# Two-layer decoder step: adaLN modulation, attention and pooling mixer, gated FFNs

A Trainium2 kernel in Tile, and a series of changes to it. Each change is traced through the code, then its result is given.

The kernel streams weight tiles over the sync queue; ScalarE copies each half into a float32r high part, VectorE subtracts to get the low part, and TensorE sums three products per block in PSUM. Each of two layers runs an FFN, a mixer of 36 projected chunks with attention and pooling, and a second FFN. Apart from the first two blocks of layer 0, which come from `ada0`, the adaLN weights arrive as quarters: `Filler.load` fetches one, `ada_use` multiplies four of them into one `pa`, and `ada_finish` writes the result to `mods`. Generators such as `qk_norm`, `sample` and `prompt` are interleaved with the weight stream by `Clock`, which only estimates time while the instructions are written out. Slots, data order and semaphores come from Tile, according to which instruction writes and reads each tile.

## The inputs

The reference program's inputs, by name, type and shape:

~~~text
x_prompt: float32 [1, 256, 1024]
x_sample: float32 [8, 1, 1024]
cache_k_g0: float32 [2, 8, 128, 4, 64]
cache_v_g0: float32 [2, 8, 128, 4, 64]
cache_k_g1: float32 [2, 8, 256, 4, 64]
cache_v_g1: float32 [2, 8, 256, 4, 64]
cache_k_g2: float32 [2, 8, 256, 4, 64]
cache_v_g2: float32 [2, 8, 256, 4, 64]
state_pool: float32 [2, 8, 15, 256]
c_prompt: float32 [1, 1024]
c_sample: float32 [8, 1024]
w_ada: float32 [2, 1024, 9216]
b_ada: float32 [2, 9216]
norm_g: float32 [2, 3, 1024]
ffn_w1: float32 [2, 2, 1024, 5632]
ffn_w2: float32 [2, 2, 2816, 1024]
w_in: float32 [2, 1024, 4608]
q_norm_g: float32 [2, 64]
k_norm_g: float32 [2, 64]
w_oa: float32 [2, 768, 1024]
pool_w: float32 [2, 4, 64, 64]
pool_scale: float32 [2, 256]
w_op: float32 [2, 256, 1024]
w_out: float32 [2, 1024, 1024]
~~~

## The kernel

This version passes the check below. Parts that the changes do not touch are left out, as marked.

~~~python
import heapq
from contextlib import ExitStack
import concourse.bass as bass
import concourse.tile as tile
from concourse import mybir
from concourse._compat import with_exitstack
F32 = mybir.dt.float32
F32R = mybir.dt.float32r
I32 = mybir.dt.int32
AF = mybir.ActivationFunctionType
OP = mybir.AluOpType
AX = mybir.AxisListType
PSUM = bass.MemoryType.PSUM
P = 128
D = 1024
KC = 8
FF = 2816
FC = 22
NP = 256
NS = 8
NT = NP + NS
DEPTH = 2
EPS = 1e-6
SEGS = ((0, 32), (32, 16), (48, 4))
PIECES = (([(0, 0, 13)], 0, 13), ([(0, 0, 13)], 13, 13), ([(0, 0, 6), (1, 6, 7)], 26, 13),
          ([(1, 0, 9), (2, 9, 4)], 39, 13))
ADA_BUFS = 7
ADA_LOAD = (set(range(4, 26)) | {36, 40, 52, 53, 54, 55, 56, 57, 60, 61, 62, 63, 64, 77, 79, 81, 83, 85, 87, 89},
            {2, 3, 4, 5, 6, 7, 14, 16, 18, 20, 22, 24, 26, 36, 40, 52, 53, 54, 55, 56, 57})
ADA_USE = ({10: 5, 15: 5, 20: 5, 66: 5}, {10: 6})
ADA_MIX = 2
ADA_SPAN = (5,)
FIRST = ((0, 2), (2, 4), (4, 6), (6, 8))
FIRST_LOADS = (("a", 0), ("w", 0), ("a", 1), ("w", 1), ("a", 2), ("w", 2), ("a", 3), ("w", 3))
FIRST_ORDER = (("warm", 28), ("use", 0, 1), ("warm", 3), ("rms",), ("high", 0), ("high", 1), ("norm", 0), ("low", 0),
               ("low", 2), ("warm", 12), ("use", 1, 1), ("mm", 0, 0), ("low", 1), ("low", 3), ("use", 1, 0), ("high", 2),
               ("norm", 1), ("low", 4), ("high", 3), ("low", 6), ("warm", 8), ("mm", 1, 0), ("use", 2, 1), ("mm", 0, 1),
               ("mm", 1, 1), ("low", 5), ("low", 7), ("use", 2, 0), ("norm", 2), ("warm", 6), ("mm", 2, 0), ("mm", 2, 1),
# ... lines 39 to 41 left out
SLOPES = [2.0 ** (-8.0 * h / 12) for h in range(1, 13)]
C_DIST = 0
C_BO = C_DIST + 256 + 384
C_CNT = C_BO + 36
C_I2 = C_CNT + 2 * 16
C_FM = C_I2 + 64
C_G = C_FM + 2
C_PM = C_G + 16
C_BLK = C_PM + 2
C_NEG = C_BLK + 128
C_SB = C_NEG + 128
C_IW = C_SB + 55
C_LM = C_IW + 2
C_N = C_LM + 1
F_ID = 0
F_C = F_ID + 128
F_N = F_C + KC * 32
R_B = 0
R_G = R_B + DEPTH * 72
R_QG = R_G + DEPTH * 24
R_KG = R_QG + DEPTH
R_PS = R_KG + DEPTH
R_N = R_PS + DEPTH * 2
class Clock:
    LATENCY = 0.35
    def __init__(self):
        self.t, self.n, self.tasks = 0.0, 0, []
        self.free_at = {}
    def free(self, what):
        while self.free_at.get(what, 0.0) > self.t:
            yield min(self.free_at[what] - self.t, 0.3)
    def hold(self, what, eng=None):
        self.free_at[what] = eng.t + self.LATENCY if eng else 1e9
    def spawn(self, gen, delay=0.0):
        self.n += 1
        heapq.heappush(self.tasks, (self.t + delay, self.n, gen))
    def run(self, until):
        while self.tasks and self.tasks[0][0] <= until:
            _, n, gen = heapq.heappop(self.tasks)
            d = next(gen, None)
            if d is not None:
                heapq.heappush(self.tasks, (self.t + d, n, gen))
    def tick(self, dt):
        self.t += dt
        self.run(self.t)
    def drain(self):
        while self.tasks:
            self.t = max(self.t, self.tasks[0][0])
            self.run(self.t)
class Engine:
    def __init__(self, eng, clock, fixed, each):
        self.eng, self.clock, self.fixed, self.each, self.t = eng, clock, fixed, each, 0.0
    def __getattr__(self, name):
        f = getattr(self.eng, name)
        def emit(*a, **k):
            n = 1
            for d in (a[1] if name == "tensor_reduce" else a[0]).shape[1:]:
                n *= d
            self.t = max(self.t, self.clock.t + 0.2) + self.fixed + self.each * n
            return f(*a, **k)
        return emit
    def done(self):
        return max(0.0, self.t - self.clock.t) + Clock.LATENCY
class Weights:
    RAW, HI, LO = 3, 4, 4
    def __init__(self, nc, act, vec, src, raw_pool, hi_pool, lo_pool, on_tile):
        self.nc, self.A, self.V = nc, act, vec
        self.rp, self.hp, self.lp = raw_pool, hi_pool, lo_pool
        self.on_tile, self.bufs = on_tile, self.HI
        self.src, self.n = src, src.shape[0]
        self.raw, self.hi, self.lo = {}, {}, {}
        self.loaded = self.high = self.low = self.seen = 0
    def load_to(self, n):
        while self.loaded < min(n, self.n):
            t = self.rp.tile([P, 16 * 128], F32, name="wraw")
            self.nc.sync.dma_start(t, self.src[self.loaded])
            self.raw[self.loaded] = t
            self.loaded += 1
    def half(self, i):
        return self.raw[i // 2][:, (i % 2) * 1024:(i % 2) * 1024 + 1024]
    def high_to(self, n):
        while self.high < min(n, 2 * self.n):
            i = self.high
            self.load_to(i // 2 + 1)
            self.hi[i] = self.hp.tile([P, 1024], F32R, name="whi", bufs=self.bufs)
            self.A.copy(self.hi[i], self.half(i))
            self.high += 1
    def low_one(self, n):
        j, c = n // 2, n % 2 * 512
        if j not in self.lo:
            self.lo[j] = self.lp.tile([P, 1024], F32R, name="wlo", bufs=self.bufs)
        self.V.tensor_tensor(self.lo[j][:, c:c + 512], self.half(j)[:, c:c + 512],
                                     self.hi[j][:, c:c + 512].bitcast(F32), op=OP.subtract)
    def low_to(self, n):
        while self.low < min(n, 4 * self.n):
            i, c = self.low // 2, self.low % 2 * 512
            self.high_to(i + 1)
            if c == 0:
                self.lo[i] = self.lp.tile([P, 1024], F32R, name="wlo", bufs=self.bufs)
            self.V.tensor_tensor(self.lo[i][:, c:c + 512], self.half(i)[:, c:c + 512],
                                         self.hi[i][:, c:c + 512].bitcast(F32), op=OP.subtract)
            self.low += 1
    def get(self, b, ahead=True):
        t, i = b // 16, b // 8
        if ahead:
            while self.seen <= t:
                self.on_tile(self.seen)
                self.seen += 1
            self.high_to(i + self.HI)
            self.low_to(b // 4 + 2 * self.LO - 2)
            self.load_to(t + self.RAW)
        c = (b % 8) * 128
        return self.hi[i][:, c:c + 128], self.lo[i][:, c:c + 128]
@with_exitstack
def decoder_step_kernel(ctx: ExitStack, tc: tile.TileContext, wts, ada0, ada, xin, first_in, consts_in, sel_in,
# ... lines 157 to 159 left out
    pool = lambda name, bufs, **kw: ctx.enter_context(tc.tile_pool(name=name, bufs=bufs, **kw))
# ... lines 161 to 175 left out
    V = Engine(nc.vector, clock, 0.07, 1.04e-3)
    A = Engine(nc.scalar, clock, 0.15, 0.86e-3)
    G = Engine(nc.gpsimd, clock, 0.15, 2.2e-3)
    fc = cst.tile([P, F_N], F32, name="fc")
    nc.scalar.dma_start(fc, first_in)
    par = cst.tile([P, R_N], F32, name="par")
    nc.sync.dma_start(par, params_in)
    x = cst.tile([P, KC, NT], F32, name="x")
    cc = cst.tile([P, C_N], F32, name="cc")
    hs = cst.tile([P, 12, P], F32R, name="hs")
    ident = fc[:, F_ID:F_ID + 128]
    ones_d = cst.tile([P, P], F32, name="ones_d")
# ... lines 188 to 190 left out
    qg8 = cst.tile([P, DEPTH], F32, name="qg8")
    cst1 = ones_d[:, 0:1]
    acc = cst.tile([P, 288], F32, name="acc")
    G.memset(acc[:, NT:288], 1.0)
    mods = [modp.tile([P, 9, KC, 9], F32, name="mods") for _ in range(DEPTH)]
# ... lines 196 to 198 left out
    def ada_use(n):
        done = []
        for _ in range(min(n, len(ada_raw))):
            (l, k, q), t = ada_raw.pop(0)
            if q == 0:
                if l * 9 + k - 2 in ADA_SPAN:
                    ada_acc["pa"] = ps_ada.tile([P, 256], F32, name="pa")
                else:
                    ada_acc["pa"] = ps_sc.tile([P, 256], F32, name="pa", tag="sc")
            pa = ada_acc["pa"]
            for r in range(2):
                for c in range(4):
                    nc.tensor.matmul(pa[32 * c:32 * c + 32], sc_t[:, 2 * q + r], t[:, r, c],
                                     start=(q + r == 0), stop=(q == 3 and r == 1), tile_position=(0, 32 * c))
            clock.t += 0.93
            if q == 3:
                done.append((l, k, 0, KC, pa))
        return done
    def ada_group(n):
        done = ada_use(n)
        yield 1.0
        for d in done:
            ada_finish(*d)
    def ada_steps(l, k, m0, m1, pa):
        n = m1 - m0
        tt = sml.tile([P, KC, 32], F32, name="tt", bufs=1)
# ... lines 225 to 234 left out
        elif k % 3 == 2:
            V.tensor_scalar(dst, dst, 0.5, None, op0=OP.mult)
    def ada_finish(*args):
        for _ in ada_steps(*args):
            pass
    class Filler:
        def __init__(self, pool_, n):
            self.pool, self.n, self.done = pool_, n, []
            now["fill"] = self
        def load(self):
            if not ada_order:
                return
            a = ada_order.pop(0)
            if -self.n % ADA_BUFS < 2 or self.n > ADA_BUFS and not self.pool:
                t = adap.tile([P, 2, 4, 256], F32, name="araw", bufs=2)
            else:
                t = self.pool.tile([P, 2, 4, 256], F32, name="araw", tag="ax", bufs=ADA_BUFS - 2)
            self.n -= 1
            l, k, q = a
            nc.sync.dma_start(t, ada[(l * 9 + k) * 4 + q - 8].rearrange("p (k c n) -> p k c n", k=2, c=4))
            ada_raw.append((a, t))
        def use(self, n):
            self.done += ada_use(n)
        def finish(self):
            while self.done:
                ada_finish(*self.done.pop(0))
    now = {}
    copies = []
    for kv in range(2):
        copies.append((og0[kv], cg0[kv]))
        for src, dst in ((cg1, og1), (cg2, og2)):
            for i in range(4):
                copies.append((dst[kv, :, 2 * i:2 * i + 2], src[kv, :, 2 * i:2 * i + 2]))
    copies.append((opool, cpool))
    COPY_AT = ({77, 79, 81}, {25, 27, 29} | set(range(60, 92, 2)))
    def on_tile(t):
        l, u = divmod(t, wts.shape[0] // DEPTH)
        if u in ADA_LOAD[l] and "fill" in now:
            for _ in range(2 if (l, u) == (0, 53) else 1):
                now["fill"].load()
        if u in ADA_USE[l]:
            clock.spawn(ada_group(ADA_USE[l][u]), 2.5)
        if t == 4:
            nc.sync.dma_start(cc, consts_in)
            w = W.raw[t]
            G.tensor_copy(sml.tile([P, 1], F32, name="tab"), w[:, 0:1])
            nc.gpsimd.dma_start(hs, sel_in)
        if u in COPY_AT[l] and copies:
            o, i = copies.pop(0)
            nc.sync.dma_start(o, i)
    W = Weights(nc, A, V, wts, rawp, hip, lop, on_tile)
    def rsqrt(v, y, t, a, side=iter(())):
        V.tensor_scalar(t, v.bitcast(I32), 1, None, op0=OP.logical_shift_right)
        next(side, None)
        V.tensor_scalar(y.bitcast(I32), t, -1.0, 1595932665.0, op0=OP.mult, op1=OP.add)
        next(side, None)
        V.scalar_tensor_tensor(a, y, -0.703952253, y, op0=OP.mult, op1=OP.mult)
        next(side, None)
        V.tensor_tensor(a, a, v, op=OP.mult)
        next(side, None)
        V.scalar_tensor_tensor(y, a, 0.703952253 * 2.38924456, y, op0=OP.add, op1=OP.mult)
        next(side, None)
        V.tensor_tensor(a, y, y, op=OP.mult)
        next(side, None)
        V.tensor_tensor(a, a, v, op=OP.mult)
        next(side, None)
        V.scalar_tensor_tensor(a, a, -10.0 / 3.0, a, op0=OP.add, op1=OP.mult)
        next(side, None)
        V.scalar_tensor_tensor(y, a, 5.0, y, op0=OP.add, op1=OP.mult)
    def sumsq(m):
        if m == 0:
            A.activation(acc[:, 0:NT], x[:, 0], AF.Square)
            return
        sq = sml.tile([P, NT], F32, name="sq", bufs=4)
        A.activation(sq, x[:, m], AF.Square)
        yield 0.0 if m == KC - 1 else A.done()
        V.scalar_tensor_tensor(acc[:, 0:NT], acc[:, 0:NT], EPS * D / P if m == KC - 1 else 0.0, sq,
                                       op0=OP.add, op1=OP.add)
    def rms(side=iter(())):
        ps = ps_oo.tile([P, 288], F32, name="oo")
        nc.tensor.matmul(ps, ones_d, acc, start=True, stop=True)
        vt = sml.tile([P, 9, 32], F32, name="vt", bufs=1)
        next(side, None)
        V.transpose(vt.rearrange("p b r -> p (b r)"), ps)
        return vt
    def rms_rows(vt, side=iter(())):
        y = sml.tile([P, 9], F32, name="ny")
        rsqrt(vt[:, :, 0], y, sml.tile([P, 9], I32, name="nt"), sml.tile([P, 9], F32, name="na"), side)
        rb = sml.tile([P, 9, 32], F32, name="rb", bufs=1)
        rb = rb.rearrange("p b r -> p (b r)")
        V.transpose(rb, y.unsqueeze(2).to_broadcast([P, 9, 32]))
        return rb
    def h_samples(l, i, m0, m1):
        md = mods[l]
        n = m1 - m0
        hs = sml.tile([P, KC, NS], F32, name="hs")[:, 0:n]
# ... lines 331 to 340 left out
    def h_scale(l, i, m, rb, t):
        V.scalar_tensor_tensor(t, x[:, m, 0:NP], mods[l][:, 3 * i + 1, m, 0:1], rb[:, 0:NP],
                                       op0=OP.mult, op1=OP.mult)
    def h_shift(l, i, m, hi, t):
        A.activation(hi[:, m, 0:NP], t, AF.Identity, bias=mods[l][:, 3 * i, m, 0:1])
    def h_low(l, i, m, hi, lo, t):
        V.scalar_tensor_tensor(lo[:, m, 0:NP], t, mods[l][:, 3 * i, m, 0:1],
                                       hi[:, m, 0:NP].bitcast(F32), op0=OP.add, op1=OP.subtract)
    def new_h():
        return hp.tile([P, KC, NT], F32R, name="h_hi"), hp.tile([P, KC, NT], F32R, name="h_lo")
    def norm_mod(l, i, fill):
        fill.use(2)
        smp = h_samples(l, i, 0, KC)
        def before():
            if fill.done:
                yield from ada_steps(*fill.done.pop(0))
            yield
            next(smp)
# ... lines 359 to 361 left out
        ht = adap.tile([P, KC, NP], F32, name="ht", tag="araw", bufs=2)
# ... lines 363 to 377 left out
    def block(ps, b, ah, first, ahead=True):
        wh, wl = W.get(b, ahead)
        nc.tensor.matmul(ps, wh, ah, start=first, stop=False)
        nc.tensor.matmul(ps, wl, ah, start=False, stop=False)
        return wh
    def mm(ps, b, ops):
        n = len(ops)
        for k, (ah, al) in enumerate(ops):
            wh = block(ps, b + k, ah, k == 0)
            nc.tensor.matmul(ps, wh, al, start=False, stop=(k == n - 1))
            clock.tick(0.363)
        return b + n
    def mm_late(chunks, ops):
        n = len(ops)
        held = []
        for k, (ah, al) in enumerate(ops):
            for ps, b in chunks:
                held.append((k, ps, block(ps, b + k, ah, k == 0), al))
        for k, ps, wh, al in held:
            nc.tensor.matmul(ps, wh, al, start=False, stop=(k == n - 1))
        clock.tick(0.363 * n * len(chunks))
        return chunks[-1][1] + n
    def act_table(f):
        t = sml.tile([P, 1], F32, name="tab")
        A.activation(t, cst1, f)
    def acc_tile():
        return ps_mm.tile([P, NT], F32, name="mm")
    def residual(l, k, m, ps):
        g = mods[l][:, k, m]
        t = sml.tile([P, NS], F32, name="rs")
        V.scalar_tensor_tensor(x[:, m, 0:NP], ps[:, 0:NP], g[:, 0:1], x[:, m, 0:NP],
                                       op0=OP.mult, op1=OP.add)
        V.tensor_tensor(t, ps[:, NP:NT], g[:, 1:9], op=OP.mult)
        V.tensor_tensor(x[:, m, NP:NT], x[:, m, NP:NT], t, op=OP.add)
        if not (l == DEPTH - 1 and k == 8):
            clock.spawn(sumsq(m), 0.0 if m == KC - 1 else 0.8)
            clock.run(clock.t)
    def ffn(l, i, b, h, nxt):
        hh, hl = h
        with tc.tile_pool(name="ffn", bufs=1) as fp:
            ah = fp.tile([P, FC, NT], F32R, name="ah")
            al = fp.tile([P, FC, NT], F32R, name="al")
# ... lines 420 to 428 left out
            def gated(c, pg, pu, s, a):
                A.activation(s, pg, AF.Silu)
                V.tensor_tensor(a, s, pu, op=OP.mult)
                yield min(V.done(), 2.7)
                A.copy(ah[:, c], a)
                yield min(A.done(), 2.7)
                V.tensor_tensor(al[:, c], a, ah[:, c].bitcast(F32), op=OP.subtract)
            for c in range(FC):
                if c < len(ready):
                    pg, pu = ready[c]
                else:
                    pg, pu = acc_tile(), acc_tile()
                if c < len(ready):
                    pass
                elif c == 0:
                    b = mm_late([(pg, b), (pu, b + KC)], ops)
                else:
                    b = mm(pg, b, ops)
                    b = mm(pu, b, ops)
                s = fp.tile([P, NT], F32, name="fsi", tag="ft", bufs=5)
                a = fp.tile([P, NT], F32, name="fa", tag="ft", bufs=5)
# ... lines 450 to 452 left out
            for m in range(KC):
                py = acc_tile()
                b = mm(py, b, ops)
                residual(l, 3 * i + 2, m, py)
                if not nxt:
                    nc.sync.dma_start(yout[:, m], x[:, m])
            if nxt:
                h = norm_mod(*nxt, fill)
        return b, h
    def mixer(l, b, h):
        hh, hl = h
        mp = ctx.enter_context(ExitStack())
        mp_ = mp.enter_context(tc.tile_pool(name="mix", bufs=1))
        ax = ExitStack()
        at = ax.enter_context(tc.tile_pool(name="att", bufs=1))
        hops = [(hh[:, k], hl[:, k]) for k in range(KC)]
        fill = Filler(None, ADA_MIX + ADA_BUFS)
        tg = mp_.tile([P, 16, NT], F32, name="tg")
        oh = mp_.tile([P, 6, NT], F32R, name="oh")
        ol = mp_.tile([P, 6, NT], F32R, name="ol")
        ph = mp_.tile([P, 2, NT], F32R, name="ph")
        pl = mp_.tile([P, 2, NT], F32R, name="pl")
        rows = at.tile([P, 14, NT], F32, name="rows")
        qn = tg[:, 10:16]
        n16 = 16 + NP
        sqkv = at.tile([P, 9, 64], F32, name="sqkv")
        yq = at.tile([P, NT], F32, name="yq", tag="z")
        def kv_load(src, i):
            _, s0, n = PIECES[i]
            t = at.tile([P, n * 64], F32, name="kv", bufs=3)
            nc.gpsimd.dma_start(t, src[l, :, s0 * 64:(s0 + n) * 64])
            return t
        def qk_chunk(j, ps, ss):
            dst = qn[:, j] if j < 6 else rows[:, j - 6]
            g = qg8[:, l:l + 1] if j < 6 else par[:, R_KG + l:R_KG + l + 1]
            sq = sml.tile([P, NT], F32, name="sq", bufs=4)
            A.activation(sq, ps, AF.Square)
            A.activation(dst, ps, AF.Copy, scale=g)
            st["sq"].append(sq)
            if j % 4 < 3:
                return
            yield A.done()
            i = j // 4
            for c in range(4):
                nc.tensor.matmul(ss[32 * c:32 * c + 32], cc[:, C_BO + 4 - 2 * i:C_BO + 36 - 2 * i], st["sq"].pop(0),
                                 start=(i == 0), stop=(i == 2), tile_position=(0, 32 * c))
            clock.t += 0.5
            if j == 11:
                clock.spawn(qk_norm(ss))
        def qk_norm(ss):
            vt = at.tile([P, 2, NT], F32, name="vq", tag="sw", bufs=2)
            v, t = vt[:, 0], vt[:, 1]
            V.tensor_scalar(v, ss, EPS, None, op0=OP.add)
            rsqrt(v, yq, t.bitcast(I32), t)
            yr = at.tile([P, 2, NT], F32R, name="yr", tag="sw", bufs=2)
            yh, ys = yr[:, 0], yr[:, 1]
            V.tensor_copy(yh, yq)
            V.scalar_tensor_tensor(ys, yh.bitcast(F32), cc[:, C_LM:C_LM + 1], yq, op0=OP.mult, op1=OP.add)
            yield V.done()
            for j0 in range(0, 12, 3):
                yield from clock.free("sc")
                yield from clock.free("tr")
                pb = [ps_sc.tile([P, NT], F32, name="sc") for _ in range(2)]
                pb.append(ps_tr.tile([P, NT], F32, name="tr"))
                for e in range(3):
                    nc.tensor.matmul(pb[e], hs[:, j0 + e], ys, start=True, stop=True)
                clock.t += 0.37
                for e in range(3):
                    j = j0 + e
                    dst = qn[:, j] if j < 6 else rows[:, j - 6]
                    V.tensor_tensor(dst, dst, pb[e], op=OP.mult)
                clock.hold("sc", V)
                clock.hold("tr", V)
            st["qk"] = True
            start()
        def v_rows():
            va = st["va"] = at.tile([P, 2, 256], F32, name="va")
            vb = st["vb"] = at.tile([P, 4, 2, 128], F32, name="vb")
            for c in range(3):
                yield from clock.free("tr")
                pt = ps_tr.tile([P, 4, 128], F32, name="tr")
                for i in range(4):
                    src = rows[:, 6 + i % 2, i // 2 * 128:i // 2 * 128 + 128] if c == 0 else st["vg"][:, c - 1, i].rearrange("p g k -> p (g k)")
                    nc.tensor.transpose(pt[:, i], src, ident)
                clock.t += 0.65
                A.copy(va.rearrange("p t (h d) -> p (t h) d", h=2) if c == 0 else vb[:, :, c - 1], pt)
                clock.hold("tr", A)
        def sample():
            for src, c0, t in ((qn, 0, 0), (rows, 0, 3), (rows, 6, 6)):
                z = at.tile([P, 3, 4, 2, NS, 2], F32, name="z", tag="z")
                for e in range(2):
                    fm = cc[:, C_FM + e:C_FM + e + 1]
                    for q in range(2):
                        V.tensor_scalar(z[:, :, :, q, :, e],
                                                src[:, c0 + q:c0 + 6:2, NP:NT].unsqueeze(2).to_broadcast([P, 3, 4, NS]),
                                                fm, None, op0=OP.mult)
                yield V.done()
                yield from clock.free("tr")
                pz = ps_tr.tile([P, 3, 64], F32, name="tr")
                for i in range(3):
                    nc.tensor.matmul(pz[:, i], z[:, i].rearrange("p s a b c -> p (s a b c)"),
                                     cc[:, C_I2:C_I2 + 64], start=True, stop=True)
                clock.t += 0.65
                V.tensor_copy(sqkv[:, t:t + 3], pz)
                clock.hold("tr", V)
            s55 = at.tile([P, 55], F32, name="s55")
            for i, (gs, s0, n) in enumerate(PIECES):
                yield from kv_wait()
                kk = kv.pop(0)[0].rearrange("p (s d) -> p s d", d=64)
                for g, a0, n_ in gs:
                    V.tensor_tensor(kk[:, a0:a0 + n_], kk[:, a0:a0 + n_],
                                            sqkv[:, g].unsqueeze(1).to_broadcast([P, n_, 64]), op=OP.mult)
                yield V.done()
                V.tensor_reduce(s55[:, s0:s0 + n], kk, axis=AX.X, op=OP.add)
                clock.spawn(kv_next(), V.done())
            sp = at.tile([P, 3, 64], F32, name="sp")
            V.tensor_tensor(sp, sqkv[:, 3:6], sqkv[:, 0:3], op=OP.mult)
            V.tensor_reduce(s55[:, 52:55], sp, axis=AX.X, op=OP.add)
            V.tensor_tensor(s55, s55, cc[:, C_SB:C_SB + 55], op=OP.add)
            m1 = at.tile([P, 1], F32, name="m1")
            V.tensor_reduce(m1, s55, axis=AX.X, op=OP.max)
            yield V.done()
            yield from clock.free("tr")
            pt = ps_tr.tile([P, P], F32, name="tr")
            nc.tensor.transpose(pt, m1.to_broadcast([P, P]), ident)
            mb = at.tile([P, P], F32, name="mb", tag="sp")
            V.tensor_tensor(mb, pt, cc[:, C_NEG:C_NEG + 128], op=OP.add)
            nm = at.tile([P, 1], F32, name="nm")
            V.tensor_reduce(nm, mb, axis=AX.X, op=OP.max, negate=True)
            clock.hold("tr", V)
            yield V.done()
            p55 = at.tile([P, 55], F32, name="p55")
            l1 = at.tile([P, 1], F32, name="l1")
            A.activation(p55, s55, AF.Exp, bias=nm, accum_out=l1)
            yield A.done()
            yield from clock.free("tr")
            pt = ps_tr.tile([P, 1], F32, name="tr")
            nc.tensor.matmul(pt, cc[:, C_BLK:C_BLK + 128], l1, start=True, stop=True)
            rl = at.tile([P, 1], F32, name="rl")
            V.reciprocal(rl, pt)
            clock.hold("tr", V)
            V.tensor_scalar(p55, p55, rl, None, op0=OP.mult)
            os = at.tile([P, 3, 64], F32, name="os", tag="sp")
            o2 = at.tile([P, 64], F32, name="o2")
            for g in range(3):
                V.tensor_scalar(os[:, g], sqkv[:, 6 + g], p55[:, 52 + g:53 + g], None, op0=OP.mult)
            yield V.done()
            for i, (gs, s0, n) in enumerate(PIECES):
                yield from kv_wait()
                vv = kv.pop(0)[0].rearrange("p (d s) -> p d s", s=n)
                for g, a0, n_ in gs:
                    w = vv[:, :, a0:a0 + n_]
                    V.tensor_tensor(w, w, p55[:, s0 + a0:s0 + a0 + n_].unsqueeze(1).to_broadcast([P, 64, n_]),
                                            op=OP.mult)
                yield V.done()
# ... lines 608 to 611 left out
            zo = at.tile([P, 3, 2, 64], F32, name="zo", tag="z")
            for e in range(2):
                V.tensor_scalar(zo[:, :, e], os, cc[:, C_PM + e:C_PM + e + 1], None, op0=OP.mult)
            yield V.done()
            yield from clock.free("tr")
            po = ps_tr.tile([P, 6, NS], F32, name="tr")
            for g in range(3):
# ... lines 619 to 624 left out
            V.tensor_tensor(ol[:, :, NP:NT], po, oh[:, :, NP:NT].bitcast(F32), op=OP.subtract)
            clock.hold("tr", V)
        def prompt(t, hp_):
            nk = t + 1
            u = 2 * t + hp_
            while st["scored"] < u or st["ended"] < u - 1:
                yield 0.4
            q0, w0 = t * 128, nk * 128
            w = w0 + 128
            s = at.tile([P, 2, w], F32, name="s", tag="sw", bufs=2)
            by4 = rows[:, 0:6, 0:NP].rearrange("p c (t a j) -> p c a t j", t=2, a=4)
            yield from clock.free("sc")
            sc = [ps_sc.tile([P, w], F32, name="sc") for _ in range(2)]
            for e in range(2):
                r = 64 * e
                nc.tensor.matmul(sc[e][:, 0:w0], qn[r:r + 64, hp_, q0:q0 + 128], rows[r:r + 64, hp_, 0:w0],
                                 start=True, stop=True, tile_position=(r, 0))
            for g in (1, 2):
                for a in range(4):
                    for e in range(2):
                        r, m = 64 * e, 32 * a
                        nc.tensor.matmul(sc[e][m:m + 32, w0 + 64 * g - 64:w0 + 64 * g],
                                         qn[r:r + 64, 2 * g + hp_, q0 + m:q0 + m + 32], by4[r:r + 64, 2 * g + hp_, a],
                                         start=True, stop=True, tile_position=(r, m))
            clock.t += 0.22 * nk + 0.55
            d0 = C_DIST + 256 * t
            for e in range(2):
                V.scalar_tensor_tensor(s[:, e], cc[:, d0:d0 + w], -SLOPES[2 * hp_ + e], sc[e],
                                               op0=OP.mult, op1=OP.add)
            clock.hold("sc", V)
            st["scored"] += 1
            nm = at.tile([P, 2], F32, name="pnm", bufs=2)
            l1 = at.tile([P, 2], F32, name="pl1", bufs=2)
            rl = at.tile([P, 2], F32, name="prl", bufs=2)
            V.tensor_reduce(nm, s, axis=AX.X, op=OP.max, negate=True)
            yield V.done()
            for e in range(2):
                A.activation(s[:, e], s[:, e], AF.Exp, bias=nm[:, e:e + 1], accum_out=l1[:, e:e + 1])
            yield A.done()
            V.reciprocal(rl, l1)
            yield from clock.free("sc")
            yield from clock.free("tr")
            pt = [ps_tr.tile([P, nk + 1, 128], F32, name="tr"), ps_sc.tile([P, nk + 1, 128], F32, name="pt", tag="sc")]
            for e in range(2):
                for i in range(nk + 1):
                    nc.tensor.transpose(pt[e][:, i], s[:, e, i * 128:i * 128 + 128], ident)
            clock.t += 0.22 * nk + 0.4
            for e in range(2):
                A.copy(s[:, e], pt[e].rearrange("p a b -> p (a b)"))
            clock.hold("tr", A)
            clock.hold("sc", A)
            yield A.done() + 0.3
            yield from clock.free("oo")
            po = ps_oo.tile([P, 3, 128], F32, name="oo")
            pb = acc_tile()[:, 0:128]
            for a in range(4):
                for g, out in ((0, po[:, 1]), (1, pb)):
                    for e in range(2):
                        r, d = 64 * g, 64 * e
                        nc.tensor.matmul(out[d:d + 64, 32 * a:32 * a + 32], st["vb"][r:r + 64, a, hp_, d:d + 64],
                                         s[r:r + 64, e, w0 + 32 * a:w0 + 32 * a + 32],
                                         start=True, stop=True, tile_position=(r, d))
            for e in range(2):
                nc.tensor.matmul(po[64 * e:64 * e + 64, 2], rl[:, e:e + 1].to_broadcast([P, 64]), ident,
                                 start=True, stop=True, tile_position=(0, 64 * e))
            for kt in range(nk):
                for e in range(2):
                    d = 64 * e
                    nc.tensor.matmul(po[d:d + 64, 0], st["va"][:, kt, hp_ * 128 + d:hp_ * 128 + d + 64],
                                     s[:, e, kt * 128:kt * 128 + 128], start=(kt == 0), stop=(kt == nk - 1),
                                     tile_position=(0, d))
            clock.t += 0.22 * nk + 0.8
            st["ended"] += 1
            of = at.tile([P, 4, 128], F32, name="of", bufs=2)
            A.copy(of[:, 3], po[:, 2])
            clock.hold("oo")
            yield A.done()
            by = of[:, 3].unsqueeze(1)
            V.tensor_tensor(of[:, 0:2], po[:, 0:2], by.to_broadcast([P, 2, 128]), op=OP.mult)
            V.tensor_tensor(of[:, 2], pb, of[:, 3], op=OP.mult)
            clock.hold("oo", V)
            yield V.done()
            dh = oh[:, hp_:6:2, q0:q0 + 128]
            A.copy(dh, of[:, 0:3])
            yield A.done()
            V.tensor_tensor(ol[:, hp_:6:2, q0:q0 + 128], of[:, 0:3], dh.bitcast(F32), op=OP.subtract)
        def pooling():
            sm = at.tile([P, 2, NS], F32, name="sm")
            sa = at.tile([P, 2, 16 + NT], F32, name="sa")
            sb = at.tile([P, 2, 16 + NP], F32, name="sb")
# ... lines 715 to 744 left out
            pp = [ps_sc.tile([P, NT], F32, name="sc") for _ in range(2)]
# ... lines 746 to 757 left out
            for c in range(2):
                V.scalar_tensor_tensor(pl[:, c], pp[c], psc[c], ph[:, c].bitcast(F32),
                                               op0=OP.mult, op1=OP.subtract)
            clock.hold("sc", V)
            st["pool"] = True
        def start():
            if st.get("qk") and st.get("v"):
                clock.spawn(v_rows())
                clock.spawn(sample())
                for i in range(4):
                    clock.spawn(prompt(i // 2, i % 2))
        st = {"scored": 0, "ended": 0, "sq": []}
        kv = []
        def kv_next():
            n = st["kvn"]
            st["kvn"] += 1
            if n < 2 * len(PIECES):
                kv.append((kv_load(ksamp if n < len(PIECES) else vsamp, n % len(PIECES)), clock.t + 6.0))
            yield
        def kv_wait():
            while not kv or kv[0][1] > clock.t:
                yield 0.3
        st["vg"] = at.tile([P, 2, 4, 2, 64], F32, name="vg")
        st["kvn"] = 0
        st["state"] = at.tile([P, 2, NS, 15], F32, name="state")
        nc.gpsimd.dma_start(st["state"], state[l])
        st["pw"] = at.tile([P, 2, P], F32, name="pw")
        nc.gpsimd.dma_start(st["pw"], poolw_in[l])
        ss = ps_oo.tile([P, NT], F32, name="oo")
        two = [acc_tile(), acc_tile()]
        b = mm_late([(two[0], b), (two[1], b + KC)], hops)
        for j in range(36):
            if j < 2:
                ps = two[j]
            else:
                ps = acc_tile()
                b = mm(ps, b, hops)
            if j in (3, 5, 7):
                clock.spawn(kv_next())
            if j == 26:
                while not st.get("qk"):
                    clock.tick(0.2)
                nc.sync.dma_start(rows_out[l], rows)
            if j == 13:
                act_table(AF.Exp)
# ... lines 803 to 805 left out
            elif j < 20:
                if j < 18:
                    A.copy(rows[:, j - 6], ps)
                    if j > 13:
                        G.tensor_copy(st["vg"][:, j % 2, :, (j - 14) // 2].rearrange("p a (t k) -> p t a k", t=2),
                                      rows[:, j - 6, 0:NP].rearrange("p (t a k) -> p t a k", t=2, a=4))
                else:
                    A.copy(rows[:, j - 6, 0:NP].rearrange("p (t j a) -> p t j a", t=2, a=4),
                           ps[:, 0:NP].rearrange("p (t a j) -> p t j a", t=2, a=4))
                    A.copy(rows[:, j - 6, NP:NT], ps[:, NP:NT])
                if j == 17:
                    st["v"] = True
                    start()
                if j == 19:
                    clock.spawn(pooling(), 0.5)
            else:
                while j == 30 and st["scored"] < 4:
                    clock.tick(0.2)
                A.activation(tg[:, j - 20], ps, AF.Tanh, scale=0.5)
        while not st.get("pool"):
            clock.tick(0.2)
        for m in range(KC):
            pp = acc_tile()
            b = mm(pp, b, [(ph[:, k], pl[:, k]) for k in range(2)])
            V.scalar_tensor_tensor(tg[:, 8 + m], tg[:, 8 + m], 1.0, pp, op0=OP.add, op1=OP.mult)
        done = ada_use(ADA_MIX)
        clock.drain()
        ax.close()
        with tc.tile_pool(name="out", bufs=1) as op_:
            fill.pool = op_
            for d in done:
                ada_finish(*d)
            mh, ml = new_h()
            def merged(m):
                V.tensor_tensor(tg[:, m], tg[:, m], tg[:, 8 + m], op=OP.add)
                yield V.done()
                A.copy(mh[:, m], tg[:, m])
                yield A.done()
                V.tensor_tensor(ml[:, m], tg[:, m], mh[:, m].bitcast(F32), op=OP.subtract)
# ... lines 845 to 855 left out
            for m in range(KC):
                if m > 1:
                    py.append(acc_tile())
                    b = mm(py[m], b, mops)
                residual(l, 5, m, py[m])
            h = norm_mod(l, 2, fill)
        mp.close()
        return b, h
# ... lines 864 to 866 left out
    if ne > 1:
        early.append((acc_tile(), ps_tr.tile([P, NT], F32, name="tr")))
    if ne > 2:
        early.append(tuple(ps_sc.tile([P, NT], F32, name="sc") for _ in range(2)))
    with tc.tile_pool(name="start", bufs=1) as sp:
        first = {}
        def first_load(j):
            m0, m1 = FIRST[j]
            for k in (1, 0):
                n = KC * 128 * (m1 - m0)
                t = sp.tile([P, n], F32, name="a0", tag=f"a{n}",
                            bufs=2 * sum(m1 - m0 == b - a for a, b in FIRST))
                o = KC * 256 * m0 + (1 - k) * n
                nc.sync.dma_start(t, ada0[:, o:o + n])
                first[j, k] = t.rearrange("p (k c n) -> p k c n", k=KC, c=4)
        def first_use(j, k):
            m0, m1 = FIRST[j]
            pa = ps_ada.tile([P, 32 * (m1 - m0)], F32, name="pa")
            t = first.pop((j, k))
            for r in range(KC):
                for c in range(4):
                    nc.tensor.matmul(pa[32 * c:32 * c + 32], sc_t[:, r], t[:, r, c],
                                     start=(r == 0), stop=(r == KC - 1), tile_position=(0, 32 * c))
            return ada_steps(0, k, m0, m1, pa)
        def first_norm(j):
# ... lines 892 to 896 left out
            ts = [sp.tile([P, NP], F32, name="ht", bufs=4) for m in range(m0, m1)]
# ... lines 898 to 903 left out
        def first_products(j, *tiles):
            for t in tiles:
                for e in range(2):
                    for k in range(*FIRST[j]):
                        ps = early[t][e]
                        wh = block(ps, 16 * t + KC * e + k, hi[:, k], k == 0, False)
                        nc.tensor.matmul(ps, wh, lo[:, k], start=False, stop=(k == KC - 1))
        def first_part(step, i, half):
            pools = W.hp, W.lp
            if half // 2 == 2:
                W.hp, W.lp, W.bufs = sp, sp, 2
            step(i)
            W.hp, W.lp, W.bufs = *pools, W.HI
        def first_high(i):
            first_part(W.high_to, i + 1, i)
        def first_low(n):
            first_part(W.low_one, n, n // 2)
            W.low = n + 1
        def warm(n):
            pw = ps_oo.tile([P, 512], F32, name="oo")
            for _ in range(n):
                nc.tensor.matmul(pw, wr[:, 0:P], wr, start=True, stop=True)
        def first_rms():
            vt = rms()
            steps = first_use(0, 0)
            def side():
                yield
                yield
                yield
                yield from steps
            rows_ = rms_rows(vt, side())
            for _ in steps:
                pass
            return rows_
# ... lines 938 to 946 left out
        wr = sp.tile([P, 512], F32R, name="wr")
# ... lines 948 to 967 left out
def _positions():
    import numpy as np
    return np.arange(NP).reshape(2, 32, 4).transpose(0, 2, 1).reshape(NP)
# ... lines 971 to 1015 left out
def _first(call):
    import numpy as np
    f = np.zeros((P, F_N), np.float32)
    f[:, F_ID:F_ID + 128] = np.eye(P)
    ct = np.zeros((P, KC, 32), np.float32)
    ct[:, :, :9] = call.T.reshape(KC, P, 9).transpose(1, 0, 2)
    f[:, F_C:] = ct.reshape(P, -1)
    return f
def _sample_rows(caches, l):
    import numpy as np
    out = []
    for g, (s0, n) in enumerate(SEGS):
        a = caches[g][l][:, ::(1, 4, 16)[g]]
        a = a.reshape(NS, 4, n, 2, 2, 64).transpose(1, 3, 0, 4, 2, 5)
        out.append(a.reshape(P, n, 64))
    return np.concatenate(out, axis=1)
def kernel(**inputs):
# ... lines 1033 to 1038 left out
    def blocks(w, order):
        k, m = w.shape
        t = w.reshape(k // P, P, m // P, P)
        return t.transpose(*order)
    def tiles(w):
        w = w.reshape(-1, 16, P, P)
        return w.transpose(0, 2, 1, 3).reshape(-1, P, 2048)
# ... lines 1046 to 1068 left out
    par[:, R_QG:R_KG] = np.tile(a["q_norm_g"], (1, 2)).T
    par[:, R_KG:R_PS] = np.tile(a["k_norm_g"], (1, 2)).T
# ... lines 1071 to 1099 left out
    for name, v in ins.items():
        v = np.ascontiguousarray(v)
        arrays[f"in_{name}_dram"] = v
        args.append(nc.dram_tensor(f"in_{name}_dram", v.shape, f32, kind="ExternalInput").ap())
    for name, shape in outs.items():
        args.append(nc.dram_tensor(f"out_{name}_dram", shape, f32, kind="ExternalOutput").ap())
# ... lines 1106 to 1129 left out
~~~

## The check

Each version is built for the chip and then run in the instruction-level simulator with its race detector on. The run must end, and the outputs must be finite and agree with the reference within bounds. A version can fail by a data race (a PSUM bank conflict among them), a semaphore race, a deadlock, NaN or inf, wrong values, a read of memory that it has not written, or a refusal by the build. The simulator fills memory that was never written with NaN and refuses most reads of bytes that still belong to an earlier tile. Tile gives a tile its slot at its first write; tiles of one tag take their slots in the order in which the code first writes them, while other ready work may be reordered; a deadlock over slots is found when the kernel is built.

## Change 1, to the kernel above

This one passes the check and is taken as given; a later change starts from it.

~~~diff
--- before.py
+++ after.py
@@ -25,11 +25,10 @@
 PIECES = (([(0, 0, 13)], 0, 13), ([(0, 0, 13)], 13, 13), ([(0, 0, 6), (1, 6, 7)], 26, 13),
           ([(1, 0, 9), (2, 9, 4)], 39, 13))
 ADA_BUFS = 7
-ADA_LOAD = (set(range(4, 26)) | {36, 40, 52, 53, 54, 55, 56, 57, 60, 61, 62, 63, 64, 77, 79, 81, 83, 85, 87, 89},
-            {2, 3, 4, 5, 6, 7, 14, 16, 18, 20, 22, 24, 26, 36, 40, 52, 53, 54, 55, 56, 57})
-ADA_USE = ({10: 5, 15: 5, 20: 5, 66: 5}, {10: 6})
-ADA_MIX = 2
-ADA_SPAN = (5,)
+ADA_LOAD = (set(range(4, 26)) | {36, 40, 53, 54, 55, 56, 57, 60, 61, 62, 63, 64, 77, 79, 81, 83, 85, 87, 89},
+            {2, 3, 4, 5, 6, 7, 8, 10, 11, 12, 17, 18, 20, 22, 23, 25, 26, 36, 40, 53, 54, 55, 56})
+ADA_USE = ({10: 5, 15: 5, 20: 5, 66: 5}, {9: 5, 15: 5})
+ADA_SPAN = (5, 14)
 FIRST = ((0, 2), (2, 4), (4, 6), (6, 8))
 FIRST_LOADS = (("a", 0), ("w", 0), ("a", 1), ("w", 1), ("a", 2), ("w", 2), ("a", 3), ("w", 3))
 FIRST_ORDER = (("warm", 28), ("use", 0, 1), ("warm", 3), ("rms",), ("high", 0), ("high", 1), ("norm", 0), ("low", 0),
@@ -245,7 +244,7 @@
             if not ada_order:
                 return
             a = ada_order.pop(0)
-            if -self.n % ADA_BUFS < 2 or self.n > ADA_BUFS and not self.pool:
+            if -self.n % ADA_BUFS < 2:
                 t = adap.tile([P, 2, 4, 256], F32, name="araw", bufs=2)
             else:
                 t = self.pool.tile([P, 2, 4, 256], F32, name="araw", tag="ax", bufs=ADA_BUFS - 2)
@@ -270,8 +269,7 @@
     def on_tile(t):
         l, u = divmod(t, wts.shape[0] // DEPTH)
         if u in ADA_LOAD[l] and "fill" in now:
-            for _ in range(2 if (l, u) == (0, 53) else 1):
-                now["fill"].load()
+            now["fill"].load()
         if u in ADA_USE[l]:
             clock.spawn(ada_group(ADA_USE[l][u]), 2.5)
         if t == 4:
@@ -466,7 +464,7 @@
         ax = ExitStack()
         at = ax.enter_context(tc.tile_pool(name="att", bufs=1))
         hops = [(hh[:, k], hl[:, k]) for k in range(KC)]
-        fill = Filler(None, ADA_MIX + ADA_BUFS)
+        fill = Filler(None, ADA_BUFS)
         tg = mp_.tile([P, 16, NT], F32, name="tg")
         oh = mp_.tile([P, 6, NT], F32R, name="oh")
         ol = mp_.tile([P, 6, NT], F32R, name="ol")
@@ -479,8 +477,8 @@
         yq = at.tile([P, NT], F32, name="yq", tag="z")
         def kv_load(src, i):
             _, s0, n = PIECES[i]
-            t = at.tile([P, n * 64], F32, name="kv", bufs=3)
-            nc.gpsimd.dma_start(t, src[l, :, s0 * 64:(s0 + n) * 64])
+            t = at.tile([P, n * 64], F32, name="kv", bufs=2)
+            nc.sync.dma_start(t, src[l, :, s0 * 64:(s0 + n) * 64])
             return t
         def qk_chunk(j, ps, ss):
             dst = qn[:, j] if j < 6 else rows[:, j - 6]
@@ -500,24 +498,21 @@
             if j == 11:
                 clock.spawn(qk_norm(ss))
         def qk_norm(ss):
-            vt = at.tile([P, 2, NT], F32, name="vq", tag="sw", bufs=2)
-            v, t = vt[:, 0], vt[:, 1]
+            v = at.tile([P, NT], F32, name="vq", tag="s", bufs=4)
             V.tensor_scalar(v, ss, EPS, None, op0=OP.add)
-            rsqrt(v, yq, t.bitcast(I32), t)
-            yr = at.tile([P, 2, NT], F32R, name="yr", tag="sw", bufs=2)
-            yh, ys = yr[:, 0], yr[:, 1]
+            t = at.tile([P, NT], I32, name="tq", tag="s", bufs=4)
+            rsqrt(v, yq, t, t.bitcast(F32))
+            yh, ys = [at.tile([P, NT], F32R, name="yr", tag="s", bufs=4) for _ in range(2)]
             V.tensor_copy(yh, yq)
             V.scalar_tensor_tensor(ys, yh.bitcast(F32), cc[:, C_LM:C_LM + 1], yq, op0=OP.mult, op1=OP.add)
             yield V.done()
-            for j0 in range(0, 12, 3):
+            for j0 in range(0, 12, 2):
                 yield from clock.free("sc")
-                yield from clock.free("tr")
                 pb = [ps_sc.tile([P, NT], F32, name="sc") for _ in range(2)]
-                pb.append(ps_tr.tile([P, NT], F32, name="tr"))
-                for e in range(3):
+                for e in range(2):
                     nc.tensor.matmul(pb[e], hs[:, j0 + e], ys, start=True, stop=True)
-                clock.t += 0.37
-                for e in range(3):
+                clock.t += 0.25
+                for e in range(2):
                     j = j0 + e
                     dst = qn[:, j] if j < 6 else rows[:, j - 6]
                     V.tensor_tensor(dst, dst, pb[e], op=OP.mult)
@@ -575,7 +570,7 @@
             yield from clock.free("tr")
             pt = ps_tr.tile([P, P], F32, name="tr")
             nc.tensor.transpose(pt, m1.to_broadcast([P, P]), ident)
-            mb = at.tile([P, P], F32, name="mb", tag="sp")
+            mb = at.tile([P, P], F32, name="mb")
             V.tensor_tensor(mb, pt, cc[:, C_NEG:C_NEG + 128], op=OP.add)
             nm = at.tile([P, 1], F32, name="nm")
             V.tensor_reduce(nm, mb, axis=AX.X, op=OP.max, negate=True)
@@ -792,7 +787,7 @@
             else:
                 ps = acc_tile()
                 b = mm(ps, b, hops)
-            if j in (3, 5, 7):
+            if j in (3, 5):
                 clock.spawn(kv_next())
             if j == 26:
                 while not st.get("qk"):
@@ -828,13 +823,10 @@
             pp = acc_tile()
             b = mm(pp, b, [(ph[:, k], pl[:, k]) for k in range(2)])
             V.scalar_tensor_tensor(tg[:, 8 + m], tg[:, 8 + m], 1.0, pp, op0=OP.add, op1=OP.mult)
-        done = ada_use(ADA_MIX)
         clock.drain()
         ax.close()
         with tc.tile_pool(name="out", bufs=1) as op_:
             fill.pool = op_
-            for d in done:
-                ada_finish(*d)
             mh, ml = new_h()
             def merged(m):
                 V.tensor_tensor(tg[:, m], tg[:, m], tg[:, 8 + m], op=OP.add)
~~~

## Change 2, on top of change 1

~~~diff
--- before.py
+++ after.py
@@ -498,11 +498,12 @@
             if j == 11:
                 clock.spawn(qk_norm(ss))
         def qk_norm(ss):
-            v = at.tile([P, NT], F32, name="vq", tag="s", bufs=4)
+            vt = at.tile([P, 2, NT], F32, name="vq", tag="sw", bufs=2)
+            v, t = vt[:, 0], vt[:, 1]
             V.tensor_scalar(v, ss, EPS, None, op0=OP.add)
-            t = at.tile([P, NT], I32, name="tq", tag="s", bufs=4)
-            rsqrt(v, yq, t, t.bitcast(F32))
-            yh, ys = [at.tile([P, NT], F32R, name="yr", tag="s", bufs=4) for _ in range(2)]
+            rsqrt(v, yq, t.bitcast(I32), t)
+            yr = at.tile([P, 2, NT], F32R, name="yr", tag="sw", bufs=2)
+            yh, ys = yr[:, 0], yr[:, 1]
             V.tensor_copy(yh, yq)
             V.scalar_tensor_tensor(ys, yh.bitcast(F32), cc[:, C_LM:C_LM + 1], yq, op0=OP.mult, op1=OP.add)
             yield V.done()
@@ -517,7 +518,6 @@
                     dst = qn[:, j] if j < 6 else rows[:, j - 6]
                     V.tensor_tensor(dst, dst, pb[e], op=OP.mult)
                 clock.hold("sc", V)
-                clock.hold("tr", V)
             st["qk"] = True
             start()
         def v_rows():
@@ -657,18 +657,15 @@
                 A.activation(s[:, e], s[:, e], AF.Exp, bias=nm[:, e:e + 1], accum_out=l1[:, e:e + 1])
             yield A.done()
             V.reciprocal(rl, l1)
-            yield from clock.free("sc")
-            yield from clock.free("tr")
-            pt = [ps_tr.tile([P, nk + 1, 128], F32, name="tr"), ps_sc.tile([P, nk + 1, 128], F32, name="pt", tag="sc")]
             for e in range(2):
+                yield from clock.free("tr")
+                pt = ps_tr.tile([P, nk + 1, 128], F32, name="tr")
                 for i in range(nk + 1):
-                    nc.tensor.transpose(pt[e][:, i], s[:, e, i * 128:i * 128 + 128], ident)
-            clock.t += 0.22 * nk + 0.4
-            for e in range(2):
-                A.copy(s[:, e], pt[e].rearrange("p a b -> p (a b)"))
-            clock.hold("tr", A)
-            clock.hold("sc", A)
-            yield A.done() + 0.3
+                    nc.tensor.transpose(pt[:, i], s[:, e, i * 128:i * 128 + 128], ident)
+                clock.t += 0.11 * nk + 0.25
+                A.copy(s[:, e], pt.rearrange("p a b -> p (a b)"))
+                clock.hold("tr", A)
+            yield A.done()
             yield from clock.free("oo")
             po = ps_oo.tile([P, 3, 128], F32, name="oo")
             pb = acc_tile()[:, 0:128]
~~~

The change packs the scratch of `qk_norm` into two-row tiles under tag `sw`, removes its hold on `tr`, and makes `prompt` transpose each half of `s` through its own `ps_tr` tile. Two things are to be checked: whether `vt` and `yr` are fully read before `prompt` reuses the `sw` slots, and whether each `pt` is copied out before the next `ps_tr` tile needs its slot.

`vt` and `yr` are the first two tiles written under `sw`, which has two slots. `v` and `t` are last read inside `rsqrt`, whose final line reads `a`, the row `t`; `yh` and `ys` are then computed from `yq`. `ys` is last read by the twelve matmuls of the six rounds. `prompt` is spawned only by `start()`, after `st["qk"] = True`, so all these readers precede any `s`. The first `s` takes the slot of `vt`, the second that of `yr`. Later, `st["ended"] < u - 1` keeps at most two prompts unfinished, and `st["ended"] += 1` follows the last matmuls that read `s`. Every reuse of `sw` waits only on earlier instructions.

Each `pt` is written by nk + 1 transposes and read by one `A.copy`, with no `yield` between. The next `ps_tr` tile, whether for e = 1 or from `v_rows`, is first written after that copy in the code, so its slot waits on no later instruction. `qk_norm` takes no `ps_tr` tile here, so the removed hold guarded nothing.

Verdict: it passes the check.

Result: the version passed the check.

## Change 3, to the kernel above

~~~diff
--- before.py
+++ after.py
@@ -25,8 +25,8 @@
 PIECES = (([(0, 0, 13)], 0, 13), ([(0, 0, 13)], 13, 13), ([(0, 0, 6), (1, 6, 7)], 26, 13),
           ([(1, 0, 9), (2, 9, 4)], 39, 13))
 ADA_BUFS = 7
-ADA_LOAD = (set(range(4, 26)) | {36, 40, 52, 53, 54, 55, 56, 57, 60, 61, 62, 63, 64, 77, 79, 81, 83, 85, 87, 89},
-            {2, 3, 4, 5, 6, 7, 14, 16, 18, 20, 22, 24, 26, 36, 40, 52, 53, 54, 55, 56, 57})
+ADA_LOAD = (set(range(4, 26)) | {36, 40, 52, 53, 54, 55, 56, 57, 58, 60, 61, 62, 63, 64, 77, 79, 81, 83, 85, 87, 89},
+            {2, 3, 4, 5, 6, 7, 14, 16, 18, 20, 22, 24, 26, 36, 40, 53, 54, 55, 56, 57})
 ADA_USE = ({10: 5, 15: 5, 20: 5, 66: 5}, {10: 6})
 ADA_MIX = 2
 ADA_SPAN = (5,)
@@ -270,8 +270,7 @@
     def on_tile(t):
         l, u = divmod(t, wts.shape[0] // DEPTH)
         if u in ADA_LOAD[l] and "fill" in now:
-            for _ in range(2 if (l, u) == (0, 53) else 1):
-                now["fill"].load()
+            now["fill"].load()
         if u in ADA_USE[l]:
             clock.spawn(ada_group(ADA_USE[l][u]), 2.5)
         if t == 4:
~~~

The change issues one load instead of two at tile 53 of layer 0, adds a load at tile 58 there, and removes the load at tile 52 of layer 1. Two things are to be checked: whether all quarters in `ada_order` are loaded before the `mods` built from them are read, and whether each `araw` tile chosen by `self.n` has a free slot in its pool.

`ada` holds (18 − 2) · 4 = 64 quarters, since layer 0's k = 0 and 1 come from `ada0`. Layer 0 now lists 22 + 21 = 43 tiles with one load each, as many loads as with the double at tile 53. Layer 1 lists 20 tiles. The sum is 63, so the last quarter, (1, 8, 3), is never taken from `ada_order`. `ada_use` appends to `done` only at `q == 3`. Index 15, layer 1 with k = 8, therefore receives q = 0, 1 and 2 and no more; `ada_finish` never runs for it and `mods[1][:, 8]` is never written. In the last FFN, `residual(l, 3 * i + 2, m, py)` has l = 1 and i = 2, so `g = mods[l][:, k, m]` is that block. The first `V.scalar_tensor_tensor` there reads `g[:, 0:1]`, which nothing wrote; on a chip it would gate the final output with leftover bytes.

The slots are in order: layer 0's mixer loads at 36 and 40, then 52 and 53, go to `adap`, with `ada_use(ADA_MIX)` between the pairs. Tiles 54 to 58 fill five `ax` slots. The build has no slot circle, and the read of `mods` is what breaks.

Verdict: it reads memory that it has not written, or goes out of bounds.

Result: the version read memory that it had not written, or went out of bounds.

~~~text
RuntimeError: Attempt to read data for sbuf tensor mods_110 (id: 15) accessed memory that's uninitialized
~~~

## Change 4, to the kernel above

~~~diff
--- before.py
+++ after.py
@@ -509,15 +509,13 @@
             V.tensor_copy(yh, yq)
             V.scalar_tensor_tensor(ys, yh.bitcast(F32), cc[:, C_LM:C_LM + 1], yq, op0=OP.mult, op1=OP.add)
             yield V.done()
-            for j0 in range(0, 12, 3):
+            for j0 in range(0, 12, 2):
                 yield from clock.free("sc")
-                yield from clock.free("tr")
                 pb = [ps_sc.tile([P, NT], F32, name="sc") for _ in range(2)]
-                pb.append(ps_tr.tile([P, NT], F32, name="tr"))
-                for e in range(3):
+                for e in range(2):
                     nc.tensor.matmul(pb[e], hs[:, j0 + e], ys, start=True, stop=True)
-                clock.t += 0.37
-                for e in range(3):
+                clock.t += 0.25
+                for e in range(2):
                     j = j0 + e
                     dst = qn[:, j] if j < 6 else rows[:, j - 6]
                     V.tensor_tensor(dst, dst, pb[e], op=OP.mult)
~~~

The change makes `qk_norm` process the twelve chunks in pairs through `ps_sc` alone, without the third tile in `ps_tr`, and leaves `clock.hold("tr", V)` in place. Two things are to be checked: whether each of the twelve chunks is scaled once from a `pb` tile whose slot frees in order, and whether the remaining hold on `tr` leaves later users of `ps_tr` correctly ordered.

`range(0, 12, 2)` gives six rounds with e = 0 and 1, so j = j0 + e takes each value 0 to 11 once; j < 6 scales `qn[:, j]`, the rest `rows[:, j - 6]`. In a round, two matmuls write `pb[0]` and `pb[1]` from `hs[:, j]` and `ys`, and each is read by its own `V.tensor_tensor`, with no `yield` between. The next round's `pb` waits for its slots on those multiplies, which stand earlier in the code. No open `pa` takes a `ps_sc` slot meanwhile: before layer 0's mixer 22 quarters leave index 5 open, which is in `ADA_SPAN` and lies in `ps_ada`; before layer 1's, 43 + 13 = 56 quarters close index 13 exactly.

`clock.hold("tr", V)` sets `free_at["tr"]` to `V.t` plus 0.35, a finite time, as the 1e9 value applies only without an engine. `clock.free("tr")` returns once the clock passes it, so `v_rows`, `sample` and `prompt` are at most written out a little later. `qk_norm` now opens no `ps_tr` tile, and the hold claims no slot. Later `ps_tr` users are still ordered by the readers of each tile.

Verdict: it passes the check.

Result: the version passed the check.
